# A change to a kernel

A Trainium2 kernel in raw Bass. Each change is traced through the code before it is run; then its result is given, and at the end why.

## The inputs

From the reference program:

~~~python
D_MODEL = 1024
BATCH = 1
SEQ = 1024
DEPTH = 2
DEC_BATCH = 8
DEC_SEQ = 8
PAST_LEN = 8192
PAGE_SIZE = 128
N_MIXERS = 2
N_ATT_LAYERS = (DEPTH + 1) // 2
N_DN_LAYERS = DEPTH // 2
EPS = 1e-6
N_HEADS = 8
HEAD_DIM = D_MODEL // N_HEADS
N_KV_HEADS = 2
GROUP = N_HEADS // N_KV_HEADS
ATT_WIDTH = N_HEADS * HEAD_DIM
IDX_HEADS = 8
IDX_DIM = 64
TOPK_MAX = 256
Q_BLOCK = 128
ATT_SIZES = (ATT_WIDTH, N_KV_HEADS * HEAD_DIM, N_KV_HEADS * HEAD_DIM, IDX_HEADS * IDX_DIM, IDX_DIM, IDX_HEADS, ATT_WIDTH)
ATT_IN = 2 * ATT_WIDTH + 2 * N_KV_HEADS * HEAD_DIM + IDX_HEADS * IDX_DIM + IDX_DIM + IDX_HEADS
DN_HEADS = 8
DN_DK = 128
DN_DV = 128
DN_WIDTH = DN_HEADS * DN_DV
CONV_W = 4
CONV_DIM = 2 * DN_HEADS * DN_DK + DN_WIDTH
CHUNK = 64
DN_IN = CONV_DIM + DN_WIDTH + 2 * DN_HEADS
kernel_name = 'dsa_gated_deltanet_hybrid_step'
_drawn_inputs = setup_inputs
def setup_inputs(seed: int = 0) -> dict:
    key = jax.random.key(seed)
    ks = jax.random.split(key, 24)
    n_pages = PAST_LEN // PAGE_SIZE
    n_pool = (5 * DEC_BATCH * n_pages) // 4
    def nrm(k, shape, scale=1.0):
        return scale * jax.random.normal(k, shape, jnp.float32)
    page_table = jax.random.permutation(ks[7], n_pool)[: DEC_BATCH * n_pages].reshape(DEC_BATCH, n_pages).astype(jnp.int32)
    dt = jnp.exp(jax.random.uniform(ks[20], (N_DN_LAYERS, DN_HEADS), jnp.float32, np.log(1e-3), np.log(1e-1)))
    return {
        'x_prompt': nrm(ks[0], (BATCH, SEQ, D_MODEL)),
        'x_sample': nrm(ks[1], (DEC_BATCH, DEC_SEQ, D_MODEL)),
        'cache_k': nrm(ks[2], (n_pool, PAGE_SIZE, N_ATT_LAYERS, N_KV_HEADS, HEAD_DIM)),
        'cache_v': nrm(ks[3], (n_pool, PAGE_SIZE, N_ATT_LAYERS, N_KV_HEADS, HEAD_DIM)),
        'cache_idx_k': nrm(ks[4], (n_pool, PAGE_SIZE, N_ATT_LAYERS, IDX_DIM)),
        'state_dn_S': nrm(ks[5], (DEC_BATCH, N_DN_LAYERS, DN_HEADS, DN_DK, DN_DV), 0.1),
        'state_dn_conv': nrm(ks[6], (DEC_BATCH, N_DN_LAYERS, CONV_W - 1, CONV_DIM)),
        'page_table': page_table,
        'att_norm': 1.0 + nrm(ks[8], (N_ATT_LAYERS, D_MODEL), 0.05),
        'att_w_in': nrm(ks[9], (N_ATT_LAYERS, D_MODEL, ATT_IN), D_MODEL ** -0.5),
        'att_q_gain': 1.0 + nrm(ks[10], (N_ATT_LAYERS, HEAD_DIM), 0.05),
        'att_k_gain': 1.0 + nrm(ks[11], (N_ATT_LAYERS, HEAD_DIM), 0.05),
        'att_ik_gain': 1.0 + nrm(ks[12], (N_ATT_LAYERS, IDX_DIM), 0.05),
        'att_w_out': nrm(ks[13], (N_ATT_LAYERS, ATT_WIDTH, D_MODEL), ATT_WIDTH ** -0.5),
        'dn_norm': 1.0 + nrm(ks[14], (N_DN_LAYERS, D_MODEL), 0.05),
        'dn_w_in': nrm(ks[15], (N_DN_LAYERS, D_MODEL, DN_IN), D_MODEL ** -0.5),
        'dn_conv_w': nrm(ks[16], (N_DN_LAYERS, CONV_W, CONV_DIM), CONV_W ** -0.5),
        'dn_A_log': jnp.log(jax.random.uniform(ks[17], (N_DN_LAYERS, DN_HEADS), jnp.float32, 1.0, 16.0)),
        'dn_dt_bias': dt + jnp.log(-jnp.expm1(-dt)),
        'dn_o_gain': 1.0 + nrm(ks[18], (N_DN_LAYERS, DN_DV), 0.05),
        'dn_w_out': nrm(ks[19], (N_DN_LAYERS, DN_WIDTH, D_MODEL), DN_WIDTH ** -0.5),
    }
def setup_inputs(seed=0):
    import zlib
    import numpy as np
    out = dict(_drawn_inputs(seed))
    spreads = {}
    factors = {'att_q_gain': 8.0}
    for name, (base, spread) in spreads.items():
        noise = np.random.default_rng([zlib.crc32(name.encode()), seed]).standard_normal(out[name].shape)
        drawn = base * np.exp(spread * noise) if base else spread * noise
        out[name] = __import__('jax').numpy.asarray(drawn.astype(out[name].dtype))
    for name, factor in factors.items():
        out[name] = (out[name] * factor).astype(out[name].dtype)
    return out
~~~

## The kernel

This version passes the check below. Parts that the changes do not touch are left out, as marked.

~~~python
from contextlib import ExitStack
import numpy as np
import concourse.bass as bass
from concourse import mybir
F32 = mybir.dt.float32
I32 = mybir.dt.int32
U32 = mybir.dt.uint32
ALU = mybir.AluOpType
ACT = mybir.ActivationFunctionType
AX = mybir.AxisListType
P = 128
DM = 1024
KT = DM // P
SEQ = 1024
NT = SEQ // P + 1
ROWS = NT * P
DB, DS = 8, 8
NS = DB * DS
PAST = 8192
PAGE = 128
NPG = PAST // PAGE
POOLN = 640
H, G, HD = 8, 2, 128
GRP = H // G
IH, ID = 8, 64
TOPK = 256
EPS = 1e-6
NB = SEQ // P
FREE = TOPK // P
KM = [P * i * (i + 1) // 2 for i in range(NB + 1)]
CONV = 3072
CW_TAPS = 4
BIG = 1e30
# ... lines 34 to 42 stand in the diff
WR = 3
KEYS, RPG = 16, 8
SEQ_ORDER = (0, 1, 4, 5, 2, 3, 6, 7)
NGI = PAST // (KEYS * P)
# ... lines 47 to 60 left out
def chain(eng, sem):
    n = [0]
    def link(ins):
        n[0] += 1
        ins.then_inc(sem, 1)
        eng.wait_ge(sem, n[0])
    return link
# ... lines 68 to 70 left out
    return [(h, a, cw) for h in range(IH) for a in range(0, w, cw)]
def prompt_topk(keep, junk, dve, link):
# ... lines 73 to 103 stand in the diff
        link(dve.scalar_tensor_tensor(same, upto, room[:, s:s + 1], same, ALU.is_le, ALU.mult))
# ... lines 105 to 116 stand in the diff
    NTRIO = NT // 3
    XR = 3
    NEW = DS // 2
    with ExitStack() as ctx:
        def sb(name, shape, dt=F32):
            return ctx.enter_context(nc.sbuf_tensor(name, shape, dt))
        def sem(name):
            return new_sem(nc, env, "ix_" + name)
# ... lines 125 to 129 left out
        junk = sb("junk_x", [P, DM])
# ... lines 131 to 136 left out
        topj = sb("junk_topk", [P, 2 * 4 * P])
# ... lines 138 to 144 left out
        mhalf = sb("mhalf", [P, 1])
        pti = sb("pt_int", [16, DB * NGI], I32)
        ptf = sb("pt_f", [16, DB * NGI])
# ... lines 148 to 156 left out
        ident, xnT, ikT, iw_nat, key_mask = (keep[k] for k in ("ident", "xnT", "ikT", "iw_nat", "key_mask"))
# ... lines 158 to 173 left out
        parts = [(i,) + q for i in range(FREE, NB) for q in parts_of(i)]
# ... lines 175 to 177 left out
        block = ctx.enter_context(nc.Block())
# ... lines 179 to 220 left out
        def _(pool):
# ... lines 222 to 225 left out
            def rms_x(n):
# ... lines 227 to 231 left out
                pool.tensor_tensor(rsx[:, par, :], msx[:, par, :], mhalf[:], ALU.pow).then_inc(rsx_ok, 1)
            def rms_ik(n):
# ... lines 234 to 238 left out
                pool.tensor_tensor(rsi[rows(n), par, :], msi[rows(n), par, :], mhalf[rows(n), :], ALU.pow).then_inc(rsi_ok, 1)
# ... lines 240 to 317 left out
        def _(act):
            def square_x(n):
# ... lines 320 to 325 left out
                act.activation(junk[:], x[:, n % XR, :], ACT.Square, accum_out=ssx[:, par, :]).then_inc(ssx_ok, 1)
# ... lines 327 to 332 left out
            def take_keys(n):
# ... lines 334 to 343 left out
                act.activation(junk_i[rows(n), :], ikr[rows(n), n % 2, :], ACT.Square, accum_out=ssi[rows(n), n % 2, :]).then_inc(ssi_ok, 1)
# ... lines 345 to 380 left out
        def _(dve):
            link = chain(dve, dch)
            toplink = env["topk_chain"]["link"] = chain(dve, env["topk_chain"]["sem"])
            topk = prompt_topk(keep, topj, dve, toplink)
# ... lines 385 to 414 left out
            dve.tensor_copy(ptf[:], pti[:]).then_inc(ptf_ok, 1)
# ... lines 416 to 460 left out
def sample_scores(nc, env):
    d, keep = env["dram"], env["keep"]
# ... lines 463 to 466 left out
    with ExitStack() as ctx:
        def sb(name, shape, dt=F32):
            return ctx.enter_context(nc.sbuf_tensor(name, shape, dt))
        def sem(name):
            return new_sem(nc, env, name)
# ... lines 472 to 478 stand in the diff
        ident, scores, bd, wred, ikn, kraw = (keep[k] for k in ("ident", "scores", "iq_blockdiag", "iw_reduce", "ik_new", "kraw"))
# ... lines 480 to 499 left out
        block = ctx.enter_context(nc.Block())
# ... lines 501 to 599 left out
def head_project(nc, env, between):
    d, keep = env["dram"], env["keep"]
    m, NC, ACC = NT, 5, 6
    QK = (H + G) * HD
    with ExitStack() as ctx:
        def sb(name, shape, dt=F32):
            return ctx.enter_context(nc.sbuf_tensor(name, shape, dt))
        def sem(name):
            return new_sem(nc, env, "hp_" + name)
# ... lines 609 to 612 left out
        gqc = sb("gq_col", [P, 1])
        raw = sb("raw", [P, 2, QK])
# ... lines 615 to 621 stand in the diff
        mhalf = sb("mhalf_h", [P, H + G])
        tpb = ctx.enter_context(nc.psum_tensor("tpb", [P, 2, 4, P], F32))
# ... lines 624 to 649 left out
        block = ctx.enter_context(nc.Block())
        @block.gpsimd
        def _(pool):
            link = chain(pool, pool_chain)
            link(pool.memset(mhalf[:], -0.5))
            def rms_heads(n):
# ... lines 656 to 662 left out
                pool.tensor_tensor(rsh[q, par, :], msh[q, par, :], mhalf[q, :], ALU.pow).then_inc(rsh_ok, 1)
                if n >= 1:
                    pool.wait_ge(rsh_ok, n + 1)
                    pool.tensor_scalar(keep["q_scale"][:, n - 1, :], rsh[:, par, 0:H], -1.0, None, ALU.mult).then_inc(qsc_ok, 1)
# ... lines 667 to 670 left out
        def _(sp):
# ... lines 672 to 674 left out
            def store(n):
# ... lines 676 to 679 left out
                sp.dma_start(d["k_all"][out, :], raw[q, par, DM:QK]).then_inc(st[par], 16)
# ... lines 681 to 687 left out
            def first_block():
# ... lines 689 to 692 left out
                sp.dma_start(blk["gate"][:, 0, :], d["gate_d"][row, :]).then_inc(first_gate, 16)
# ... lines 694 to 760 left out
        def _(act):
# ... lines 762 to 850 left out
                        squares(n)
            for u in range(3):
# ... lines 853 to 864 stand in the diff
                for h in range(0 if n == 0 else H, H + G):
                    r = raw[q, par, h * HD:(h + 1) * HD]
                    ins = dve.scalar_tensor_tensor(r, r, rsh[q, par, h:h + 1], (gqs if h < H else gk)[q, :], ALU.mult, ALU.mult)
                ins.then_inc(nat_ok, 1)
            def gate(n, c):
                q = rows(n)
                v = sgate[q, n % 2, (c - 3) * 512:(c - 2) * 512]
                dve.wait_ge(tanh_ok, gate_at[n, c])
                dve.scalar_tensor_tensor(v, v, 1.0, acc[q, at[n, c] % ACC, :], ALU.add, ALU.mult).then_inc(acc_rd, 1)
            def gate_samples():
                v = sgate[:, 0, 0:512]
                dve.wait_ge(tanh_ok, gate_at[0, 2])
                dve.scalar_tensor_tensor(v, v, 1.0, acc[:, at[0, 2] % ACC, :], ALU.add, ALU.mult).then_inc(acc_rd, 1)
# ... lines 878 to 895 stand in the diff
                gate(n, 3)
                gate(n, 4)
def selection_homes(home):
    rows, at = {}, 4224
    for name, parts, width, dt in (("idxf", P, TOPK, F32), ("pg2", P, TOPK, F32), ("phys2", P, 2 * TOPK, F32), ("pti", P, NPG // 2, I32), ("ptf", P, NPG // 2, F32),
                                   ("off", P, 1, F32), ("rv", NS, TOPK, F32), ("ri", NS, TOPK, F32), ("take", NS, TOPK, F32), ("key", NS, TOPK, F32),
                                   ("keyi", NS, TOPK, I32), ("pgi", NS, TOPK, I32), ("ofi", NS, TOPK, I32), ("pg", NS, TOPK, F32), ("of", NS, TOPK, F32), ("phys", NS, TOPK, F32)):
# ... lines 903 to 906 left out
def extraction(env, sem):
    keep = env["keep"]
    scores, top_v, top_i = keep["scores"], keep["top_v"], keep["top_i"]
    state = {}
    def run(dve, first, last):
        link = state.setdefault("link", chain(dve, sem))
# ... lines 913 to 922 left out
def prompt_attend(nc, env, between):
    d, keep = env["dram"], env["keep"]
    ident, kT, v_nat, key_mask, wo = (keep[k] for k in ("ident", "kT", "v_nat", "key_mask", "wo"))
    NH = NB * H
    LR = 3
    OG_AT, Y_AT, RES_AT = 3, 4, 5
    SQUARE_AT, NORM_AT = 3, 6
    with ExitStack() as ctx:
        def sb(name, shape, dt=F32):
            return ctx.enter_context(nc.sbuf_tensor(name, shape, dt))
        def sem(name):
            return new_sem(nc, env, name)
        q, gate, x, og = (keep["first_blk"][k] for k in ("q", "gate", "x", "og"))
        lm = sb("lm", [P, LR, SEQ])
        nmx = sb("nmx_blk", [P, H])
        rs = sb("rs_blk", [P, H])
        ri = sb("ri_blk", [P, H])
# ... lines 940 to 944 left out
        nxt, ss, rss = keep["dn_ahead"], keep["dn_ss"], keep["dn_rs"]
        mhalf = sb("mhalf_pa", [P, 1])
        x1_in, ss_ok, rs_ok, xn_ok = [env["stores"]["dx_in0"], env["stores"]["dx_in1"]], *(env["stores"][k] for k in ("dss_ok", "drs_ok", "dxn_ok"))
        gx_in = sem("gx_in")
        half_ok = sem("half_pa")
        once = env["stores"]["pa_once"]
        q_in, g_in, xb_in = ([s, sem(t)] for s, t in zip(env["first_blk"], ("q_in1", "g_in1", "xb_in1")))
# ... lines 952 to 954 left out
        exp_ok = sem("p_ok")
        tp_done = sem("tpb_done")
# ... lines 957 to 963 stand in the diff
        turns = []
        for s in range(NH + 1):
            i, h = divmod(s, H)
            if s + 2 < NH:
                uses.append(("l", s + 2))
            if (h == OG_AT and 1 <= i) or s == NH:
                turns.append(("og", i - 1 if s < NH else NB - 1))
# ... lines 971 to 982 left out
            return tp_at[t] + (2 if t[0] == "og" else (tiles(t[1]) + 3) // 4)
        block = ctx.enter_context(nc.Block())
        @block.sync
        def _(sp):
# ... lines 987 to 990 left out
            def load_gate(i):
                sp.dma_start(gate[:, i % 2, :], d["gate_d"][rows(i), :]).then_inc(g_in[i % 2], 16)
# ... lines 993 to 998 left out
            for i in range(NB):
# ... lines 1000 to 1006 stand in the diff
                if i + 2 < NB:
                    sp.wait_ge(y_out[i % 2], 16 * (i // 2 + 1))
                    load_x(i + 2)
                if i < 2:
                    sp.dma_start(nxt[:, i, :], d["y1_d"][rows(i), :]).then_inc(x1_in[i], 16)
                if i == NORM_AT - 2:
                    sp.wait_ge(ss_ok, 2)
                    sp.dma_start(nxt[:, 2, :], d["dn_norm"][0:1, :].partition_broadcast(P)).then_inc(gx_in, 16)
                    sp.dma_start(keep["w_z0"][:], d["dn_w_in"].rearrange("l (k p) n -> p (l k) n", p=P)[:, :, CONV:CONV + 512]).then_inc(env["stores"]["wz_in0"], 16)
            for u in range(2):
# ... lines 1017 to 1029 stand in the diff
                n = at[u]
                if n >= 2:
# ... lines 1032 to 1034 left out
            def logits(hc):
                i, h = divmod(hc, H)
# ... lines 1037 to 1051 left out
            def turn_probs(hc):
                pe.wait_ge(exp_ok, hc + 1)
                turn(("p", hc), lm[:, hc % LR, :], tiles(hc))
            def weigh(hc):
                g = hc % H // GRP
                pe.wait_ge(tp_evac, turned(("p", hc)))
                if hc >= 2:
                    pe.wait_ge(o_taken, hc - 1)
                for k in range(tiles(hc)):
                    ins = pe.matmul(ops[:, hc % 2, 0:HD], pT[:, hc % 2, k, :], v_nat[:, k + 1, g * HD:(g + 1) * HD],
# ... lines 1062 to 1068 stand in the diff
                pe.wait_ge(tp_evac, turned(("og", i)))
                if i == 0:
                    pe.wait_ge(once, 16)
                for a in range(0, DM, 512):
# ... lines 1073 to 1092 left out
        def _(act):
            def exps(hc):
                h, w = hc % H, tiles(hc) * P
                act.wait_ge(lm_ok, hc + 1)
                act.activation(lm[:, hc % LR, 0:w], lm[:, hc % LR, 0:w], ACT.Exp, bias=nmx[:, h:h + 1], scale=-1.0,
                               accum_out=rs[:, h:h + 1]).then_inc(exp_ok, 1)
# ... lines 1099 to 1109 left out
            def take_out(hc):
                i, h = divmod(hc, H)
                act.wait_ge(o_done, hc + 1)
                if i >= 2 and h == 0:
                    act.wait_ge(tp_done, turned(("og", i - 2)))
                act.copy(og[:, i % 2, h * HD:(h + 1) * HD], ops[:, hc % 2, 0:HD]).then_inc(o_taken, 1)
            exps(0)
            for hc in range(NH):
# ... lines 1118 to 1120 left out
                if i == SQUARE_AT and h in (6, 7):
# ... lines 1122 to 1125 left out
                    act.activation(nxt[:, 2, :], nxt[:, t, :], ACT.Square, accum_out=ss[:, t, :]).then_inc(ss_ok, 1)
# ... lines 1127 to 1135 left out
        def _(dve):
            link = chain(dve, dv)
            def masked(hc):
                i, h = divmod(hc, H)
# ... lines 1140 to 1142 left out
                    dve.wait_ge(tp_done, turned(("p", hc - LR)))
                if hc >= H:
# ... lines 1145 to 1159 stand in the diff
                dve.wait_ge(ring_done, at["y", i] + 1)
# ... lines 1161 to 1167 stand in the diff
            for hc in range(NH):
                i, h = divmod(hc, H)
                if hc + 2 < NH:
# ... lines 1171 to 1178 stand in the diff
                    dve.wait_ge(gx_in, 16)
                    dve.scalar_tensor_tensor(nxt[:, t, :], nxt[:, t, :], rss[:, t, :], nxt[:, 2, :], ALU.mult, ALU.mult).then_inc(xn_ok, 1)
                between(dve, NX_P + int((NX_B - NX_P) * ahead / total + 0.5), NX_P + int((NX_B - NX_P) * (ahead + span(hc)) / total + 0.5))
# ... lines 1182 to 1188 left out
        for n, (key, reader) in enumerate(uses):
# ... lines 1190 to 1201 left out
def dn_inputs(nc, env, between):
    d, keep = env["dram"], env["keep"]
# ... lines 1204 to 1206 left out
    with ExitStack() as ctx:
        def sb(name, shape, dt=F32):
            return ctx.enter_context(nc.sbuf_tensor(name, shape, dt))
        def sem(name):
            return new_sem(nc, env, name)
# ... lines 1212 to 1214 left out
        junk = sb("junk_dn", [P, DM])
# ... lines 1216 to 1219 left out
        ss, rs = keep["dn_ss"], keep["dn_rs"]
        mhalf = sb("mhalf_dn", [P, 1])
# ... lines 1222 to 1232 left out
        pch = sem("pool_chain_dn")
        w_in, cw_in = env["w_ch_in"], env["cw_in"]
        sel, sel_in, top_v, top_i = keep["sel"], env["sel_in"], keep["top_v"], keep["top_i"]
        block = ctx.enter_context(nc.Block())
        @block.sync
        def _(sp):
# ... lines 1239 to 1252 left out
            for n in range(NB):
                if n == 2:
                    sp.dma_start(sel["off"], d["c_parity"]).then_inc(sel_in, 16)
                    for b in range(DB):
                        for u in range(2):
                            sp.dma_start(sel["pti"][u * NS + b * DS:u * NS + (b + 1) * DS, :],
                                         d["page_table"][b:b + 1, u * NPG // 2:(u + 1) * NPG // 2].partition_broadcast(DS)).then_inc(sel_in, 16)
# ... lines 1260 to 1271 left out
        def _(pool):
            link = chain(pool, pch)
            link(pool.memset(mhalf[:], -0.5))
            def rms(n):
                pool.wait_ge(ss_ok, n + 1)
                link(pool.tensor_scalar(ss[:, n % 2, :], ss[:, n % 2, :], 1.0 / DM, EPS, ALU.mult, ALU.add))
                pool.tensor_tensor(rs[:, n % 2, :], ss[:, n % 2, :], mhalf[:], ALU.pow).then_inc(rs_ok, 1)
# ... lines 1279 to 1281 left out
            for n in range(NB):
# ... lines 1283 to 1287 left out
                pool.tensor_tensor(gz[:, n % 2, :].rearrange("p (h e) -> p h e", h=H), th[:, n % 2, :].rearrange("p (h e) -> p h e", h=H),
                                   go[:].unsqueeze(1).broadcast_to([P, H, HD]), ALU.mult).then_inc(gz_ok, 1)
# ... lines 1290 to 1320 left out
        def _(act):
            def square(n):
# ... lines 1323 to 1327 left out
                act.activation(junk[:], x[n % XR], ACT.Square, accum_out=ss[:, n % 2, :]).then_inc(ss_ok, 1)
# ... lines 1329 to 1346 left out
        def _(dve):
            link = chain(dve, env["sel_chain"])
            def merged():
                dve.wait_ge(sel_in, 16 * (1 + 2 * DB))
                link(dve.tensor_copy(sel["idxf"], top_i[:]))
                link(dve.tensor_scalar(sel["idxf"], sel["idxf"], 2.0, sel["off"], ALU.mult, ALU.add))
                link(dve.tensor_copy(sel["rv"], top_v[NS:P, ::-1]))
                link(dve.tensor_copy(sel["ri"], sel["idxf"][NS:P, ::-1]))
                link(dve.tensor_tensor(sel["take"], sel["idxf"][0:NS, :], sel["ri"], ALU.is_lt))
                link(dve.tensor_tensor(sel["key"], top_v[0:NS, :], sel["rv"], ALU.is_equal))
                link(dve.tensor_tensor(sel["take"], sel["take"], sel["key"], ALU.mult))
                link(dve.tensor_tensor(sel["key"], top_v[0:NS, :], sel["rv"], ALU.is_gt))
                link(dve.tensor_tensor(sel["take"], sel["take"], sel["key"], ALU.max))
                link(dve.tensor_tensor(sel["key"], sel["idxf"][0:NS, :], sel["ri"], ALU.subtract))
                link(dve.tensor_tensor(sel["key"], sel["key"], sel["take"], ALU.mult))
                link(dve.tensor_tensor(sel["key"], sel["key"], sel["ri"], ALU.add))
                link(dve.tensor_copy(sel["keyi"], sel["key"]))
                link(dve.tensor_scalar(sel["pgi"], sel["keyi"], 7, None, ALU.arith_shift_right))
                link(dve.tensor_scalar(sel["ofi"], sel["keyi"], 127, None, ALU.bitwise_and))
                link(dve.tensor_copy(sel["pg"], sel["pgi"]))
                dve.tensor_copy(sel["of"], sel["ofi"])
                dve.tensor_copy(sel["ptf"], sel["pti"])
                dve.tensor_copy(sel["pg2"][0:NS, :], sel["pg"])
                link(dve.tensor_scalar(sel["pg2"][NS:, :], sel["pg"], float(-NPG // 2), None, ALU.add))
# ... lines 1371 to 1386 stand in the diff
    top_v, top_i = keep["top_v"], keep["top_i"]
    w, cw_n, ba, al, dtb = (keep[k] for k in ("w_ch", "conv_w_nat", "ba", "a_log", "dt_bias"))
    beta, g_dec = keep["beta"][:, 1:, :], keep["g"][:, 1:, :]
    NCH = CONV // P
# ... lines 1391 to 1395 left out
    QUADS = NS // STRIPS
    DIAG = 32 + H
# ... lines 1398 to 1406 stand in the diff
        return t * QT + STRIPS * (i % STRIPS) + i // STRIPS
    weight = [1 + (QT + AHEAD <= j < NS) for j in range(NU)]
    def point(j):
        return FIRST + (LAST - FIRST) * sum(weight[:j]) // sum(weight)
# ... lines 1411 to 1413 left out
    with ExitStack() as ctx:
        def sb(name, shape, dt=F32):
            return ctx.enter_context(nc.sbuf_tensor(name, shape, dt))
        def sem(name):
            return new_sem(nc, env, name)
        t1 = sb("t1_g", [P, NB, H])
        t2 = sb("t2_g", [P, NB, H])
        xp = sb("x_pad", [P, 2, 3 + SEQ])
        tail = sb("tail", [P, 3, NCH])
        nb = sb("new_buf", [3 * NCH, P])
# ... lines 1424 to 1432 stand in the diff
        hit = keep["scores"][0:NS, 0:DS * TOPK].rearrange("p (s k) -> p s k", k=TOPK)
# ... lines 1434 to 1436 left out
        mask_s = sb("mask_s", [P, 4, TOPK])
# ... lines 1438 to 1455 left out
        rs = sb("rs", [P, 1])
# ... lines 1457 to 1465 left out
        cw_t, cw_ok, zero_ok, x_ok, tail_ok, tail_t, nb_ok, conv_ok, th_ok, silu_ok = (
            sem("ch_" + s) for s in ("cw_t", "cw_ok", "zero_ok", "x_ok", "tail_ok", "tail_t", "nb_ok", "conv_ok", "th_ok", "silu_ok"))
# ... lines 1468 to 1470 left out
        mk_in, phys_ok, row_t, row_ok, mask_done, mask_ok = (sem("sel_" + s) for s in ("mk_in", "phys_ok", "row_t", "row_ok", "mask_done", "mask_ok"))
# ... lines 1472 to 1476 left out
        block = ctx.enter_context(nc.Block())
# ... lines 1478 to 1480 left out
        def _(sp):
# ... lines 1482 to 1516 left out
            for s in st:
# ... lines 1518 to 1524 stand in the diff
                if j >= KR:
# ... lines 1526 to 1544 left out
        def _(pe):
# ... lines 1546 to 1552 left out
            def row_turns():
                pe.wait_ge(phys_ok, 1)
# ... lines 1555 to 1557 left out
            def mask(t):
# ... lines 1559 to 1561 left out
                pe.matmul(lgt[:, TOPK:TOPK + 32], eq[:, t, :], selb[:].rearrange("p a b -> p (a b)"), start=True, stop=True).then_inc(mask_done, 1)
# ... lines 1563 to 1591 left out
            def turn_probs(t):
# ... lines 1593 to 1599 left out
                pe.transpose(lgt[0:32, 256:256 + P], pr[:, TOPK:TOPK + 32], ident[:]).then_inc(pt_done, 1)
# ... lines 1601 to 1666 left out
        def _(act):
            def take_half(c, s):
                act.wait_ge(mm, 2 * c + s + 1)
                if s == 0:
                    act.wait_ge(zero_ok, 1)
                    if c >= 2:
                        act.wait_ge(conv_ok, c - 1)
                act.copy(xp[:, c % 2, 3 + s * 512:3 + (s + 1) * 512], acc[:, s, :]).then_inc(x_ok, 1)
                if s == 1:
                    act.wait_ge(x_ok, 2 * c + 2)
                    act.copy(tail[:, :, c], xp[:, c % 2, SEQ:]).then_inc(tail_ok, 1)
            def gate(c):
                act.wait_ge(conv_ok, c + 1)
                if c >= 1:
                    act.wait_ge(silu_ok, c)
                act.activation(th[:], y[:, c % YR, :], ACT.Tanh).then_inc(th_ok, 1)
# ... lines 1683 to 1696 left out
            def unit(j):
# ... lines 1698 to 1701 left out
                for t in range(NQT):
                    b = QT * (t + 1)
                    if j == b:
# ... lines 1705 to 1707 left out
                        act.activation(pr[:], lg[:], ACT.Exp, bias=mx[:], accum_out=rs[:]).then_inc(ex_ok, 1)
# ... lines 1709 to 1728 left out
        def _(dve):
# ... lines 1730 to 1746 left out
                ins.then_inc(conv_ok, 1)
            def gated_conv(c):
# ... lines 1749 to 1762 stand in the diff
                link(dve.tensor_tensor(phys, phys, phys2[0:NS, 0, :], ALU.add))
                dve.scalar_tensor_tensor(phys, phys, float(PAGE), of, ALU.mult, ALU.add).then_inc(phys_ok, 1)
# ... lines 1765 to 1775 left out
            def masks():
                dve.wait_ge(mk_in, 32)
                for t in range(NQT):
                    dve.wait_ge(mask_done, t + 1)
                    dve.tensor_copy(mask_s[:, t, :], lgt[:, 0:TOPK])
                    dve.tensor_tensor(mask_n[:, t, :], lgt[:, TOPK:TOPK + 32], cmn[:], ALU.add).then_inc(mask_ok, 1)
# ... lines 1782 to 1806 left out
            def normed(t):
                dve.wait_ge(ex_ok, t + 1)
                link(dve.reciprocal(rs[:], rs[:]))
                dve.tensor_scalar(pr[:], pr[:], rs[:], None, ALU.mult).then_inc(pr_ok, 1)
# ... lines 1811 to 1818 left out
            def gated(t):
                dve.wait_ge(ot_done, t + 1)
                for g in range(G):
                    hh = slice(g * GRP, (g + 1) * GRP)
                    ins = dve.tensor_tensor(og[:, hh, t * QT:(t + 1) * QT], op[:, t % 2, (2 + g) * HD:(3 + g) * HD].rearrange("p (q h) -> p h q", h=H)[:, hh, :],
                                            gT[:, hh, t * QT:(t + 1) * QT], ALU.mult)
                ins.then_inc(o_ok, 1)
# ... lines 1826 to 1839 left out
            def step_sizes():
                link(dve.tensor_tensor(t1[:], ba[:, :, H:], dtb[:].unsqueeze(1).broadcast_to([P, NB, H]), ALU.add))
                dve.scalar_tensor_tensor(t2[:], t1[:], -1.0, t1[:], ALU.mult, ALU.max).then_inc(gb, 1)
            def decays():
                dve.wait_ge(ga, 1)
                link(dve.tensor_scalar(beta, beta, 1.0, None, ALU.add))
                link(dve.reciprocal(beta, beta))
# ... lines 1847 to 1854 stand in the diff
                if c >= 1:
                    gated_conv(c - 1)
# ... lines 1857 to 1875 left out
def dn_sample(nc, env):
    d, keep = env["dram"], env["keep"]
    ident, cw = keep["ident"], keep["conv_w"]
    NCH = CONV // P
    SEG = CW_TAPS - 1 + DS
# ... lines 1881 to 1884 left out
    with ExitStack() as ctx:
        def sb(name, shape, dt=F32):
            return ctx.enter_context(nc.sbuf_tensor(name, shape, dt))
        def sem(name):
            return new_sem(nc, env, "sm_" + name)
# ... lines 1890 to 1900 left out
        ss = sb("ss_s", [NS, 1])
        rs = sb("rs_s", [P, 1])
        mhalf = sb("mhalf_s", [NS, 1])
# ... lines 1904 to 1908 left out
        xp = sb("x_pad_s", [P, NCH, DB, SEG])
# ... lines 1910 to 1914 left out
        junk = th[0:NS, :]
# ... lines 1916 to 1929 left out
        ga, gb, ach, dch, pch = (sem(s) for s in ("ga", "gb", "act_chain", "dve_chain", "pool_chain"))
        nb_out, front_in, q1_in, gy1_in, ss_in = (env["stores"][k] for k in ("nbs_out", "front_in", "q1_in", "gy1_in", "ss_in"))
        block = ctx.enter_context(nc.Block())
        wv = d["dn_w_in"].rearrange("l (k p) n -> p (l k) n", p=P)
        @block.sync
        def _(sp):
# ... lines 1936 to 1944 left out
            sp.dma_start(w_ba[:], wv[:, :, CONV + DM:CONV + DM + 16]).then_inc(wb_in, 16)
            for u in range(3, NR):
                load(u)
            sp.dma_start(wz[:], wv[:, :, CONV:CONV + DM]).then_inc(wz_in, 16)
# ... lines 1949 to 1965 left out
        def _(pool):
# ... lines 1967 to 1974 left out
            pool.tensor_tensor(rs[0:NS, :], ss[:], mhalf[:], ALU.pow).then_inc(rs_ok, 1)
            pool.wait_ge(rs_ok, 2)
            pool.tensor_scalar(rsh[:], rs[:], 0.5, None, ALU.mult).then_inc(rs_ok, 1)
# ... lines 1978 to 1986 left out
            for c in range(2):
                v = th[0:NS, c * 512:(c + 1) * 512].rearrange("p (h e) -> p h e", h=H // 2)
                pool.wait_ge(z_rd, c + 1)
                pool.tensor_tensor(v, v, go[:].unsqueeze(1).broadcast_to([NS, H // 2, HD]), ALU.mult).then_inc(gz_ok, 1)
# ... lines 1991 to 2083 left out
        def _(dve):
# ... lines 2085 to 2109 left out
            def gated(n):
                cs = slice(n * CG, (n + 1) * CG)
                dve.wait_ge(tanh_ok, n + 1)
                dve.scalar_tensor_tensor(y[:, cs, :], thc[:, cs, :], 1.0, y[:, cs, :], ALU.add, ALU.mult).then_inc(silu_ok, 1)
# ... lines 2114 to 2133 left out
def dn_scan(nc, env):
    d, keep = env["dram"], env["keep"]
# ... lines 2136 to 2138 left out
    with ExitStack() as ctx:
        def sb(name, shape, dt=F32):
            return ctx.enter_context(nc.sbuf_tensor(name, shape, dt))
        def sem(name):
            return new_sem(nc, env, "sc_" + name)
        wo = keep["home"][:].rearrange("p (h n) -> p h n", h=H)
        S = sb("S_p", [P, H, HD])
# ... lines 2146 to 2178 left out
        mhalf = sb("mhalf_o", [P, H])
# ... lines 2180 to 2191 left out
        wo_in, qs_ok, half_ok = sem("wo_in"), sem("qs_ok"), sem("half_ok")
# ... lines 2193 to 2202 left out
        sq_ok, ssr_ok, rso_ok, og_ok, kdm_ok, gsel_ok, s_zero = (
# ... lines 2204 to 2206 left out
        dch, pch = sem("dve_chain"), sem("pool_chain")
        def steps(n):
            return (1, 2) if n == 0 else (4, 5, 6)
        def last(n):
# ... lines 2211 to 2309 left out
        block = ctx.enter_context(nc.Block())
# ... lines 2311 to 2362 left out
        def _(pe):
# ... lines 2364 to 2408 left out
            def first(n):
# ... lines 2410 to 2672 left out
        def _(dve):
# ... lines 2674 to 2711 left out
            def first(n):
# ... lines 2713 to 2802 left out
            def gated(n):
                p = n % 2
                dve.wait_ge(rso_ok, n + 1)
                if n == 1:
                    dve.wait_ge(gy1_in, 32)
                if n >= 2:
                    dve.wait_ge(gz_in[p], loads(n))
                for h in range(H):
                    if h == HG:
                        ins.then_inc(half_ok, 1)
                    ins = dve.scalar_tensor_tensor(o[:, h, :], o[:, h, :], rso[:, h:h + 1], gz[p][:, h * HD:(h + 1) * HD], ALU.mult, ALU.mult)
                ins.then_inc(og_ok, 1)
                if n == NT - 1:
                    states(n)
# ... lines 2817 to 2842 left out
    q, hh = p // 8, p % 8
# ... lines 2844 to 2859 left out
def build(nc, d):
    with ExitStack() as ctx:
        def sb(name, shape, dt=F32, c=ctx):
            return c.enter_context(nc.sbuf_tensor(name, shape, dt))
        keep = {"ident": sb("ident", [P, P]), "beta": sb("beta", [P, NT, H]), "g": sb("g", [P, NT, H])}
# ... lines 2865 to 2867 left out
        env = {"dram": d, "keep": keep, "stores": stores, "sems": []}
        late = ctx.enter_context(ExitStack())
        for name, shape, dt in (("top_v", [P, TOPK], F32), ("top_i", [P, TOPK], U32), ("og_s", [P, H, NS], F32), ("kT_new", [P, G, NS], F32),
                                ("xnT", [P, KT, NS + SEQ], F32)):
            keep[name] = late.enter_context(nc.sbuf_tensor(name, shape, dt, side="right"))
        keep["xT"] = keep["xnT"][:, :, NS:]
        late_rows = ctx.enter_context(ExitStack())
# ... lines 2875 to 2882 stand in the diff
            env["wa_in"] = [new_sem(nc, env, f"wa_in{i}") for i in range(2)]
            extract = extraction(env, stores["extract"])
            with ExitStack() as index:
                for name, shape, dt in (("ikT", [P, NS + SEQ], F32), ("iw_nat", [P, NT, IH], F32), ("iq_blockdiag", [P, DB, 64], F32), ("iw_reduce", [P, DB // 2, 32], F32),
                                        ("ik_new", [P, DB, DS // 2], F32), ("idx_page", [P, DB, NGI], U32), ("kraw", [P, RING, KEYS, ID], F32)):
                    keep[name] = sb(name, shape, dt, index)
# ... lines 2889 to 2939 left out
    ins = {k: v for k, v in a.items() if k not in ("x_sample", "x_prompt")}
# ... lines 2941 to 2964 left out
~~~

## The check

Each version is built for the chip and then run in the instruction-level simulator with its race detector on. The run must end, and the outputs must be finite and agree with the reference within bounds. A version can fail by a data race, a semaphore race, a deadlock, NaN or inf, wrong values, a read of memory that it has not written, or a refusal by the build. The simulator fills memory that was never written with NaN and refuses most reads of bytes that still belong to an earlier tile.

## Change 1, to the kernel above

~~~diff
--- before.py
+++ after.py
@@ -34,9 +34,9 @@
 Q0, K0, V0 = 0, 1024, 1280
 IQ0, IK0, IW0, G0 = 1536, 2048, 2112, 2120
 ATT_IN = 3144
-PAIRS = ((2, 3), (4, 5), (6, 7))
-UNITS = 34
-TOPK_IN = {"index": (0, 4), "index_late": (4, 15), "sample_scores": (15, 52), "heads": (52, 66), "heads_late": (66, 102)}
+GROUPS = ((2, 3), (4, 5, 6, 7))
+SEARCH = [(group, k) for group in GROUPS for k in range(32 + len(group))]
+TOPK_IN = {"index": (0, 4), "index_late": (4, 15), "sample_scores": (15, 45), "heads": (45, 54), "heads_gate": (54, 55), "heads_late": (55, len(SEARCH))}
 NX = 3 * TOPK // 8
 NX_P, NX_B = 28, 70
 NX_C = 0
@@ -73,31 +73,36 @@
     def block(i):
         return keep["key_mask"][:, KM[i]:KM[i + 1]]
     cnt, rej, cand, room = (keep[k] for k in ("bs_cnt", "bs_rej", "bs_cand", "bs_room"))
-    def count(pair, op, thr):
+    def count(group, op, thr):
         a = 0
-        for s, i in enumerate(pair):
+        for s, i in enumerate(group):
             w = (i + 1) * P
+            if s == 3:
+                link(ins)
+                a = 0
             ins = dve.tensor_scalar(junk[:, a:a + w], block(i), thr(s), 0.0, op, ALU.add, accum_out=cnt[:, s:s + 1])
             a += w
         link(ins)
     def value(s):
         return cand[:, s:s + 1].bitcast(F32)
-    def bit(pair, k):
+    def bit(group, k):
+        m = slice(0, len(group))
         if k == 0:
-            count(pair, ALU.is_ge, lambda s: 0.0)
-            link(dve.tensor_scalar(rej[:], cnt[:], float(TOPK), -1.0, ALU.is_lt, ALU.mult))
-            link(dve.tensor_scalar(cand[:], rej[:], 1 << 30, None, ALU.bitwise_xor))
+            count(group, ALU.is_ge, lambda s: 0.0)
+            link(dve.tensor_scalar(rej[:, m], cnt[:, m], float(TOPK), -1.0, ALU.is_lt, ALU.mult))
+            link(dve.tensor_scalar(cand[:, m], rej[:, m], 1 << 30, None, ALU.bitwise_xor))
         else:
             b = 31 - k
-            count(pair, ALU.is_ge, value)
-            link(dve.tensor_scalar(rej[:], cnt[:], float(TOPK), float(1 << b), ALU.is_lt, ALU.mult))
+            count(group, ALU.is_ge, value)
+            link(dve.tensor_scalar(rej[:, m], cnt[:, m], float(TOPK), float(1 << b), ALU.is_lt, ALU.mult))
             nxt = 1 << (b - 1) if b else 0
-            link(dve.scalar_tensor_tensor(cand[:], cand[:], nxt, rej[:], ALU.bitwise_xor, ALU.bitwise_xor))
-    def choose(pair, s):
+            link(dve.scalar_tensor_tensor(cand[:, m], cand[:, m], nxt, rej[:, m], ALU.bitwise_xor, ALU.bitwise_xor))
+    def choose(group, s):
+        m = slice(0, len(group))
         if s == 0:
-            count(pair, ALU.is_gt, value)
-            link(dve.tensor_scalar(room[:], cnt[:], -1.0, float(TOPK), ALU.mult, ALU.add))
-        v, w = block(pair[s]), (pair[s] + 1) * P
+            count(group, ALU.is_gt, value)
+            link(dve.tensor_scalar(room[:, m], cnt[:, m], -1.0, float(TOPK), ALU.mult, ALU.add))
+        v, w = block(group[s]), (group[s] + 1) * P
         same, upto = junk[:, 0:w], junk[:, w:2 * w]
         link(dve.tensor_scalar(same, v, value(s), None, ALU.is_equal))
         link(dve.tensor_tensor_scan(upto, same, same, 0.0, ALU.add, ALU.bypass))
@@ -105,12 +110,11 @@
         link(dve.scalar_tensor_tensor(v, v, value(s), same, ALU.is_gt, ALU.add))
         link(dve.tensor_scalar(v, v, -1.0, BIG, ALU.add, ALU.mult))
     def run(first, last):
-        for n in range(first, min(last, len(PAIRS) * UNITS)):
-            pair, k = PAIRS[n // UNITS], n % UNITS
+        for group, k in SEARCH[first:last]:
             if k < 32:
-                bit(pair, k)
+                bit(group, k)
             else:
-                choose(pair, k - 32)
+                choose(group, k - 32)
     return run
 def index_project(nc, env):
     d, keep = env["dram"], env["keep"]
@@ -472,7 +476,7 @@
         cmn = sb("new_causal", [P, NEW])
         kTs = sb("kTs", [P, 4, CW])
         rl = sb("relu_s", [P, RB, 2, CW])
-        junk = sb("junk_topk_s", [P, 2 * 8 * P])
+        junk = sb("junk_topk_s", [P, 18 * P])
         tps = ctx.enter_context(nc.psum_tensor("tps", [P, 2, 4, P], F32))
         sps = ctx.enter_context(nc.psum_tensor("sps", [P, 2, 2, CW], F32))
         rps = ctx.enter_context(nc.psum_tensor("rps", [P, 2, CW], F32))
@@ -615,7 +619,7 @@
         sq = sb("sq", [P, (H + G) // 2, HD])
         sgate = sb("sgate", [P, 2, DM])
         qTb = sb("qTb", [P, H, P])
-        junk = sb("junk_topk_h", [P, 2 * 8 * P])
+        junk = sb("junk_topk_h", [P, 18 * P])
         ssh = sb("ssh", [P, 2, H + G])
         msh = sb("msh", [P, 2, H + G])
         rsh = sb("rsh", [P, 2, H + G])
@@ -853,12 +857,12 @@
                 evac(m - 1, u)
         @block.vector
         def _(dve):
+            topk = prompt_topk(keep, junk, dve, env["topk_chain"]["link"])
+            topk(*TOPK_IN["heads"])
             dve.wait_ge(const_in, 48)
             dve.tensor_scalar(gqc[:], gqc[:], HD ** -0.5, None, ALU.mult)
             dve.tensor_scalar(gqs[:], gq[:], HD ** -0.5, None, ALU.mult).then_inc(gains_ok, 1)
             dve.wait_ge(gains_ok, 1)
-            topk = prompt_topk(keep, junk, dve, env["topk_chain"]["link"])
-            topk(*TOPK_IN["heads"])
             def norms(n):
                 q, par = rows(n), n % 2
                 dve.wait_ge(rsh_ok, n + 1)
@@ -878,18 +882,22 @@
             norms(0)
             norms(1)
             gate_samples()
-            for c in (3, 4):
-                gate(1, c)
-            parts, (u0, u1) = 2 * (m - 3), TOPK_IN["heads_late"]
-            search = 2 * (u1 - u0)
+            gate(1, 3)
+            topk(*TOPK_IN["heads_gate"])
+            gate(1, 4)
+            parts, (u0, u1) = 2 * (m - 3) + 1, TOPK_IN["heads_late"]
+            share = [1 if SEARCH[n][1] < 32 else 2 for n in range(u0, u1)] + [1] * NX_P
+            due = [sum(share[:n]) * parts // sum(share) for n in range(len(share))]
             def beside(k):
-                a, e = ((search + 3 * NX_P) * q // parts for q in (k, k + 1))
-                topk(u0 + min(a, search) // 2, u0 + min(e, search) // 2)
-                between(dve, max(a - search, 0) // 3, max(e - search, 0) // 3)
+                search = [u0 + n for n in range(u1 - u0) if due[n] == k]
+                rounds = [n for n in range(NX_P) if due[u1 - u0 + n] == k]
+                if search:
+                    topk(search[0], search[-1] + 1)
+                if rounds:
+                    between(dve, rounds[0], rounds[-1] + 1)
             for n in range(2, m):
                 k = 2 * (n - 2)
-                if n < m - 1:
-                    beside(k)
+                beside(k)
                 norms(n)
                 if n < m - 1:
                     beside(k + 1)
@@ -957,7 +965,9 @@
         tp_evac = sem("tpb_evac")
         o_done = sem("ob_done")
         o_taken = sem("ob_taken")
-        og_ok = sem("og_ok")
+        og_ok, og_last, ri_ok = sem("og_ok"), sem("og_last"), sem("ri_ok")
+        pch = sem("pool_chain_pa")
+        LAST_HALF = 2 * NB - 1
         y_out = [env["stores"][f"y1_out{u}"] for u in range(2)]
         dv = sem("dve_chain_pa")
         uses = [("l", 0), ("l", 1)]
@@ -1000,7 +1010,7 @@
                 if i + 2 < NB:
                     sp.wait_ge(ring_done, at["l", i * H + H - 1] + 1)
                     load_q(i + 2)
-                    sp.wait_ge(og_ok, (i + 1) * H)
+                    sp.wait_ge(og_ok, 2 * (i + 1))
                     load_gate(i + 2)
                 sp.wait_ge(y_ok, i + 1)
                 sp.dma_start(d["y1_d"][(i + 1) * P:(i + 2) * P, :], x[:, i % 2, :]).then_inc(y_out[i % 2], 16)
@@ -1017,13 +1027,28 @@
                 sp.wait_ge(y_out[u], 16 * (NB // 2))
         @block.gpsimd
         def _(pool):
-            pool.memset(mhalf[:], -0.5).then_inc(half_ok, 1)
-            pool.wait_ge(half_ok, 1)
-            for t in range(2):
+            link = chain(pool, pch)
+            link(pool.memset(mhalf[:], -0.5))
+            def gated(k):
+                i, u = divmod(k, 2)
+                hh = slice(4 * u, 4 * u + 4)
+                v = og[:, i % 2, 512 * u:512 * (u + 1)]
+                if u == 0:
+                    pool.wait_ge(g_in[i % 2], 16 * (i // 2 + 1))
+                pool.wait_ge(o_taken, 4 * k + 4)
+                link(pool.tensor_tensor(v, v, gate[:, i % 2, 512 * u:512 * (u + 1)], ALU.mult))
+                pool.wait_ge(ri_ok, k + 1)
+                v = v.rearrange("p (h e) -> p h e", e=HD)
+                pool.tensor_tensor(v, v, ri[:, hh].unsqueeze(2).broadcast_to([P, 4, HD]), ALU.mult).then_inc(og_ok, 1)
+            def rms(t):
                 pool.wait_ge(ss_ok, t + 1)
-                pool.tensor_scalar(ss[:, t, :], ss[:, t, :], 1.0 / DM, EPS, ALU.mult, ALU.add).then_inc(half_ok, 1)
-                pool.wait_ge(half_ok, t + 2)
+                link(pool.tensor_scalar(ss[:, t, :], ss[:, t, :], 1.0 / DM, EPS, ALU.mult, ALU.add))
                 pool.tensor_tensor(rss[:, t, :], ss[:, t, :], mhalf[:], ALU.pow).then_inc(rs_ok, 1)
+            for k in range(LAST_HALF):
+                gated(k)
+                if k == 2 * SQUARE_AT + 2:
+                    rms(0)
+                    rms(1)
         @block.tensor
         def _(pe):
             def claim(u):
@@ -1062,7 +1087,9 @@
                                     start=(k == 0), stop=(k == tiles(hc) - 1))
                 ins.then_inc(o_done, 1)
             def turn_out(i):
-                pe.wait_ge(og_ok, (i + 1) * H)
+                pe.wait_ge(og_ok, min(2 * (i + 1), LAST_HALF))
+                if i == NB - 1:
+                    pe.wait_ge(og_last, 4)
                 turn(("og", i), og[:, i % 2, :], H)
             def out_proj(i):
                 dst = claim(("y", i))
@@ -1145,15 +1172,22 @@
                     dve.wait_ge(exp_ok, hc - H + 1)
                 dve.tensor_tensor_reduce(lm[:, hc % LR, 0:w], ring[:, at["l", hc] % 2, 0:w], key_mask[:, KM[i]:KM[i] + w],
                                          keep["q_scale"][:, i, h:h + 1], 3e38, ALU.add, ALU.min, nmx[:, h:h + 1]).then_inc(lm_ok, 1)
+            def inverse(k):
+                u = k % 2
+                dve.wait_ge(exp_ok, 4 * k + 4)
+                if k >= 2:
+                    dve.wait_ge(og_ok, k - 1)
+                dve.reciprocal(ri[:, 4 * u:4 * u + 4], rs[:, 4 * u:4 * u + 4]).then_inc(ri_ok, 1)
             def normed(hc):
                 i, h = divmod(hc, H)
-                if h == 0:
+                if hc == 4 * LAST_HALF:
+                    dve.wait_ge(og_ok, LAST_HALF - 1)
                     dve.wait_ge(g_in[i % 2], 16 * (i // 2 + 1))
                 dve.wait_ge(exp_ok, hc + 1)
                 link(dve.reciprocal(ri[:, h:h + 1], rs[:, h:h + 1]))
                 dve.wait_ge(o_taken, hc + 1)
                 dve.scalar_tensor_tensor(og[:, i % 2, h * HD:(h + 1) * HD], og[:, i % 2, h * HD:(h + 1) * HD], ri[:, h:h + 1],
-                                         gate[:, i % 2, h * HD:(h + 1) * HD], ALU.mult, ALU.mult).then_inc(og_ok, 1)
+                                         gate[:, i % 2, h * HD:(h + 1) * HD], ALU.mult, ALU.mult).then_inc(og_last, 1)
             def residual(i):
                 xv = x[:, i % 2, :]
                 dve.wait_ge(xb_in[i % 2], 16 * (i // 2 + 1))
@@ -1161,7 +1195,7 @@
                 dve.tensor_tensor(xv, xv, ring[:, at["y", i] % 2, :], ALU.add).then_inc(y_ok, 1)
             def span(hc):
                 i, h = divmod(hc, H)
-                return (0.55 * (i + 1) if i >= 3 else 0.0) + (24.75 if i >= 1 and h == Y_AT else 0.0)
+                return (0.5 * i + 0.28 if i >= 3 else 0.0) + (13.9 if i >= 1 and h == Y_AT else 0.0)
             total, ahead = sum(span(hc) for hc in range(NH)), 0.0
             masked(0)
             masked(1)
@@ -1171,8 +1205,10 @@
                     masked(hc + 2)
                 if i >= 1 and h == RES_AT:
                     residual(i - 1)
-                if hc >= 2:
+                if hc - 2 >= 4 * LAST_HALF:
                     normed(hc - 2)
+                elif hc >= 2 and (hc - 2) % 4 == 3:
+                    inverse((hc - 2) // 4)
                 if i == NORM_AT and h in (6, 7):
                     t = h - 6
                     dve.wait_ge(rs_ok, t + 1)
@@ -1371,16 +1407,34 @@
             def norm(n):
                 dve.wait_ge(rs_ok, n + 1)
                 dve.scalar_tensor_tensor(x[n % XR], x[n % XR], rs[:, n % 2, :], gx, ALU.mult, ALU.mult).then_inc(xn_ok, 1)
+            def rounds(k):
+                a, e = (NX_B + (NX - NX_B) * q // (2 * NB - 2) for q in (k, k + 1))
+                between(dve, a, e)
             for n in range(NB):
+                if n < NB - 1:
+                    rounds(2 * n)
                 if n + 2 < NB:
                     norm(n + 2)
-                between(dve, NX_B + (NX - NX_C - NX_B) * min(n, NB - 1) // (NB - 1), NX_B + (NX - NX_C - NX_B) * min(n + 1, NB - 1) // (NB - 1))
+                if n < NB - 1:
+                    rounds(2 * n + 1)
+                else:
+                    merged()
                 dve.wait_ge(th_ok, 2 * n + 2)
                 for c in range(2):
                     v = th[:, n % 2, c * 512:(c + 1) * 512]
                     ins = dve.scalar_tensor_tensor(v, v, 1.0, acc[:, 3 * (n % 2) + c, :], ALU.add, ALU.mult)
                 ins.then_inc(z_rd, 1)
-            merged()
+            page_rows(keep, sel, dve, link, 0)
+def page_rows(keep, sel, dve, link, u):
+    found = keep["scores"][:, 0:NPG // 4 * TOPK].rearrange("p (g k) -> p g k", k=TOPK)
+    phys2 = sel["phys2"].rearrange("p (u k) -> p u k", u=2)
+    for g in range(NPG // 4):
+        n = u * NPG // 4 + g
+        ins = dve.tensor_scalar(found[:, g, :], sel["pg2"], float(n), sel["ptf"][:, n:n + 1], ALU.is_equal, ALU.mult)
+    link(ins)
+    for g in (8, 4, 2):
+        link(dve.tensor_tensor(found[:, 0:g, :], found[:, 0:g, :], found[:, g:2 * g, :], ALU.add))
+    link(dve.tensor_tensor(phys2[:, u, :], found[:, 0, :], found[:, 1, :], ALU.add))
 def conv_attend(nc, env, between):
     d, keep = env["dram"], env["keep"]
     ident, xT, kTn, cw, og = (keep[k] for k in ("ident", "xT", "kT_new", "conv_w", "og_s"))
@@ -1398,9 +1452,9 @@
     PROBS, WEIGH, OUT, AHEAD = 2, 4, 2, 4
     NU = NS + QT + WEIGH + OUT
     POINTS = 4 * NCH
-    FIRST = 14
+    FIRST = 10
     LAST = POINTS - 4
-    ROWS_AT, MASKS_AT = 9, 13
+    ROWS_AT, MASKS_AT = 6, 13
     GATES_AT = 4
     def query(j):
         t, i = divmod(j, QT)
@@ -1424,9 +1478,8 @@
         y = sb("y_ch", [P, YR, SEQ])
         th = sb("th_ch", [P, SEQ])
         sel = keep["sel"]
-        key, of, phys, pg2, ptf = (sel[k] for k in ("key", "of", "phys", "pg2", "ptf"))
+        key, of, phys = (sel[k] for k in ("key", "of", "phys"))
         phys2 = sel["phys2"].rearrange("p (u k) -> p u k", u=2)
-        found = keep["scores"][:, 0:NPG // 4 * TOPK].rearrange("p (g k) -> p g k", k=TOPK)
         bias = sb("slot_bias", [NS, TOPK])
         seln = sb("sel_new", [NS, DS])
         selb = sb("sel_bias", [NS, 4, DS])
@@ -1518,7 +1571,8 @@
                 sp.wait_ge(s, 16 * NCH // YR)
         @block.gpsimd
         def _(pool):
-            pool.memset(xp[:], 0.0).then_inc(zero_ok, 1)
+            pool.memset(xp[:, :, 0:CW_TAPS - 1], 0.0).then_inc(zero_ok, 1)
+            pool.wait_ge(phys_ok, 1)
             pool.memset(qpad[:], 0.0)
             pool.memset(ppad[:], 0.0).then_inc(pad_ok, 1)
             def keys(j):
@@ -1749,14 +1803,6 @@
                 yv = y[:, c % YR, :]
                 dve.wait_ge(th_ok, c + 1)
                 dve.scalar_tensor_tensor(yv, th[:], 1.0, yv, ALU.add, ALU.mult).then_inc(silu_ok, 1)
-            def page_rows(u):
-                for g in range(NPG // 4):
-                    n = u * NPG // 4 + g
-                    ins = dve.tensor_scalar(found[:, g, :], pg2, float(n), ptf[:, n:n + 1], ALU.is_equal, ALU.mult)
-                link(ins)
-                for g in (8, 4, 2):
-                    link(dve.tensor_tensor(found[:, 0:g, :], found[:, 0:g, :], found[:, g:2 * g, :], ALU.add))
-                link(dve.tensor_tensor(phys2[:, u, :], found[:, 0, :], found[:, 1, :], ALU.add))
             def rows():
                 link(dve.tensor_tensor(phys2[:, 0, :], phys2[:, 0, :], phys2[:, 1, :], ALU.add))
                 link(dve.tensor_copy(phys, phys2[NS:, 0, :]))
@@ -1847,8 +1893,7 @@
                 dve.wait_ge(ga, 2)
                 link(dve.scalar_tensor_tensor(t1[:], t1[:], 0.0, t2[:], ALU.max, ALU.add))
                 dve.scalar_tensor_tensor(g_dec, t1[:], -1.0, al[:].unsqueeze(1).broadcast_to([P, NB, H]), ALU.mult, ALU.mult)
-            page_rows(0)
-            page_rows(1)
+            page_rows(keep, sel, dve, link, 1)
             rows()
             for c in range(NCH):
                 attend(4 * c, 4 * c + 2)
@@ -2875,8 +2920,8 @@
         keep["scores"] = late_rows.enter_context(nc.sbuf_tensor("scores", [P, PAST // 2 + DS // 2], F32, side="right"))
         with ExitStack() as att:
             for name, shape, dt in (("kT", [P, G, SEQ], F32), ("v_nat", [P, NT, G * HD], F32),
-                                    ("key_mask", [P, KM[NB]], F32), ("bs_cnt", [P, 2], F32),
-                                    ("bs_rej", [P, 2], I32), ("bs_cand", [P, 2], I32), ("bs_room", [P, 2], F32), ("q_scale", [P, NB, H], F32)):
+                                    ("key_mask", [P, KM[NB]], F32), ("bs_cnt", [P, 4], F32),
+                                    ("bs_rej", [P, 4], I32), ("bs_cand", [P, 4], I32), ("bs_room", [P, 4], F32), ("q_scale", [P, NB, H], F32)):
                 keep[name] = sb(name, shape, dt, att)
             env["topk_chain"] = {"sem": new_sem(nc, env, "topk_chain")}
             env["k_in"] = [new_sem(nc, env, f"k_in{i}") for i in range(RING)]
~~~

### Trace

1. The diff, in order.
 - Constants: `GROUPS`, `SEARCH` (34 + 36 = 70 units) and new `TOPK_IN` ranges.
 - `prompt_topk`: groups of up to four, a link and `a = 0` at `s == 3`, column slices `m`.
 - `junk_topk_s` and `junk_topk_h`: 16P to 18P.
 - `head_project` vector stream: search moved ahead of `const_in`, new `heads_gate`, `beside` over 13 parts.
 - `prompt_attend`: `og_ok` per half block on gpsimd; new `og_last`, `ri_ok`, `pch`; `inverse`; changed `span`.
 - `dn_inputs`: rounds split over 14 parts, `merged()` earlier, `page_rows` 0 moved in.
 - `conv_attend`: `FIRST` 14 to 10, `ROWS_AT` 9 to 6, `MASKS_AT` still 13; smaller memset of `xp`; a `phys_ok` wait on gpsimd.
 - `bs_*` tiles: 2 to 4 columns.

2. Does the four-member count fit its scratch? For (4,5,6,7), members 0 to 2 take 5P + 6P + 7P = 18P. Member 3 then links on the third instruction and writes 0 to 8P. `choose` needs 2w = 16P. In the index phase units 0 to 14 belong to group (2,3): 3P + 4P = 7P of `topj`'s 8P. `choose(…,3)` uses `room` and `cand` column 3, present in the widened tiles. At k = 0 `rej[:, m]` and `cand[:, m]` are written for all four columns before any `value(s)`, so nothing stale is read.

3. Are all units run once? The ranges are 0-4-15-45-54-55-70. Units 55 to 69 are k = 21 to 35: eleven shares of 1 and four of 2, then 28 rounds of 1, a sum of 47. `due` is below 13 everywhere and never decreases. The loop calls `beside` with 0, 1 … 10, 11 for n = 2 to 7 and 12 for n = 8. All fifteen units and 28 rounds are issued in order.

4. Does early `topk` in `head_project` rely on the removed position? It reads `key_mask`, `bs_*` and its own `junk`, not `gq`. The gains still precede `norms(0)` by `dve.wait_ge(gains_ok, 1)`.

5. `prompt_attend`, half k = 0: gpsimd waits for `g_in[0]` at 16 and `o_taken` at 4, multiplies by gate, links, waits `ri_ok` 1, multiplies by `ri`, raises `og_ok` to 1. `inverse(0)` is issued at hc = 5 after `exp_ok` 4. Middle, k = 8: `inverse(8)` waits `og_ok` 7, so half 6, which read the same `ri` columns, is finished. Last half on gpsimd, k = 14: `inverse(14)` at hc = 61. `normed(60)` at hc = 62 waits `og_ok` 14, covering half 13's read of `ri[:, 4:8]`.

6. Can `exps` overwrite `rs` before `inverse` reads it? `exps(4k+8)` waits `lm_ok` 4k+9, from `masked(4k+8)` issued at hc = 4k+6. `inverse(k)` precedes it at 4k+5 on the vector queue, which the Trainium skill's PSUM page calls strict FIFO. An increment by `masked` thus follows the read.

7. Gate and `og` reuse: `sp.wait_ge(og_ok, 2 * (i + 1))` runs only for i up to 5, a maximum of 12 of 15. `turn_out(7)` waits for 15 and `og_last` 4; it needs four `normed` calls. Two are issued in the loop (hc 62, 63); the tail lies in left-out lines that the diff does not alter. `rms(0)`, `rms(1)` follow half 8, near hc = 37; `rs_ok` is first wanted at hc = 54. No cycle appears. The gpsimd operands are all SBUF, legal for that engine.

8. `dn_inputs`: `rounds` 0 to 13 goes from 70 to 96. `merged()` comes after the seventh iteration's gate. `page_rows(…, 0)` writes `scores` columns 0 to 4095 after `merged`'s links, when extraction is finished, and leaves `phys2[:, 0, :]`. `ptf` columns 0 to 15 and `pg2` precede it under the last link of `merged`. `phys2[:, 1, :]` is still made in the next block before `rows()`. Whether other tiles share those home bytes in the last iteration is left out.

9. `conv_attend` memset: columns 0 to 2 are zeroed; `take_half` writes 3 to 1026 in two halves; `tail` reads 1024 to 1026. Everything is written. Does the new gpsimd wait loop back? `phys_ok` comes from `page_rows` 1 and `rows()`, ahead of the loop over `c` in the vector stream, with no wait on `pad_ok` in the printed part.

10. The schedule points. The weights total 86 + 44 = 130 and `LAST` is 92. The new `point(j)` is 10 + 82·sum//130: units 0 and 1 at 10, 2 and 3 at 11, 4 at 12, 5 and 6 at 13, 16 at 20. Under the old 14, unit 0 followed `MASKS_AT = 13`; now units 0 to 4 precede it. `ROWS_AT = 6` still precedes unit 0.

11. Does that order matter? `masks()` reads `lgt[:, 0:TOPK]` and `lgt[:, TOPK:TOPK + 32]` after `mask_done`; the tensor side writes them with `start=True`. In units, `turn_probs` also writes `lgt[0:32, 256:256 + P]`. `act.activation(pr[:], lg[:], …)` runs at j == 16(t+1), so the sixteen queries' logits are gathered in units 0 to 15 of tile 0, and `mask_s` has the shape of `lgt[:, 0:TOPK]`. The name and shape point to the same bank for accumulating logits.

12. If so, the bank is first borrowed for four masks and then given to the logits. A first logits matmul must then be ordered after the vector engine's last mask read, naturally a wait on `mask_ok`. In the new tensor stream that matmul stands at point 10, while mask 0 is issued at 13: tensor waits for `mask_ok`, vector waits for `mask_done`, and neither moves. Without such a wait, `first_mm` at point 13 clears the `has_written` bits and overwrites partial sums, as the Trainium skill's PSUM page says. The unit bodies (lines 1563 to 1591) are left out, so the target bank and wait are not proved.

13. Weighing: the search, the halves of `og`, `page_rows` and the memset close by printed lines. The remaining risk is units 0 to 4 now standing before the masks that borrow `lgt`. The likely consequence is a cycle between `mask_ok` and `mask_done`; lost partial logits rank second. The forecast leans to a hang, with much doubt because the unit lines are hidden.

Verdict before the run: it deadlocks (chance of passing: 47 in 100).

### Result

The version passed the check. It also gave the right result on a Trainium2 chip.

## Why change 1 passed

A near version failed with a data race:

~~~text
RaceCondition: Single-core race (core 0)
WRITE(junk_topk) without proper synchronization with prior op WRITE(junk_topk) which is DVE instruction #77, but this WRITE is only synchronized with DVE instructions through #76.
Prior Instruction I-1323 : DVE TensorScalarPtr wait:S[topk_chain]>=3 out=[dt.float32@junk_topk_set:[[1024, 128], [1, 384]], dt.float32@bs_cnt_set:[[4, 128], [1, 1]]] in=[dt.float32@key_mask_set+384:[[4608, 128], [1, 384]], 0, 0] op0=AluOpType.is_ge reverse0=False op1=AluOpType.add reverse1=False apply_transpose=False is_tensor_scalar_addr=False is_scalar_tensor_tensor=False is_tensor_tensor_scan=False negate_second_output=False 
[cut]
~~~

From that version to this one:

~~~diff
--- before.py
+++ after.py
@@ -75,6 +75,12 @@
     cnt, rej, cand, room = (keep[k] for k in ("bs_cnt", "bs_rej", "bs_cand", "bs_room"))
     def count(group, op, thr):
+        a = 0
         for s, i in enumerate(group):
-            ins = dve.tensor_scalar(junk[:, 0:(i + 1) * P], block(i), thr(s), 0.0, op, ALU.add, accum_out=cnt[:, s:s + 1])
+            w = (i + 1) * P
+            if s == 3:
+                link(ins)
+                a = 0
+            ins = dve.tensor_scalar(junk[:, a:a + w], block(i), thr(s), 0.0, op, ALU.add, accum_out=cnt[:, s:s + 1])
+            a += w
         link(ins)
     def value(s):
@@ -471,5 +477,5 @@
         kTs = sb("kTs", [P, 4, CW])
         rl = sb("relu_s", [P, RB, 2, CW])
-        junk = sb("junk_topk_s", [P, 2 * 8 * P])
+        junk = sb("junk_topk_s", [P, 18 * P])
         tps = ctx.enter_context(nc.psum_tensor("tps", [P, 2, 4, P], F32))
         sps = ctx.enter_context(nc.psum_tensor("sps", [P, 2, 2, CW], F32))
@@ -614,5 +620,5 @@
         sgate = sb("sgate", [P, 2, DM])
         qTb = sb("qTb", [P, H, P])
-        junk = sb("junk_topk_h", [P, 2 * 8 * P])
+        junk = sb("junk_topk_h", [P, 18 * P])
         ssh = sb("ssh", [P, 2, H + G])
         msh = sb("msh", [P, 2, H + G])
~~~

The likeliest place to break was the scratch of `count`. Each `tensor_scalar` there writes a full-width output nobody reads into `junk`, and in the near version only the last instruction of a group is linked. The race detector wants two DVE writes of the same bytes ordered, here by a semaphore wait, even though both are on one engine.

The near version wrote every member from column 0: `junk[:, 0:(i + 1) * P]`. For group (2,3) the first count wrote columns 0 to 383, the second 0 to 511. The prior instruction in the message has that first shape, `[1, 384]` with `bs_cnt` column 0, and waits for `topk_chain` at 3; the message says the later write is ordered only through DVE #76, not #77. The later instruction is cut off; likely it is the second member's count.

The passing version steps `a += w`, so (2,3) uses 0 to 383 and 384 to 895. For (4,5,6,7) the first three fill 18P = 2304 columns, which is why both later scratch tiles grew to `18 * P`. The fourth, 8P wide, restarts at 0, and `if s == 3: link(ins)` makes the engine wait on the third. DVE completes in order there, so the first two are covered too. The rule comes from the message; the lines satisfy it.

The trace in hindsight. Steps 11 to 13 went wrong; step 10's points are right. Step 12 built a cycle on a `mask_ok` wait before "a first logits matmul", and step 11 on "The name and shape point to the same bank", though no printed line puts that wait before unit 0 or gathers a tile's logits in the bank early. The printed part of the scalar stream's `unit` reads `lg`, with `if j == b:` and `b = QT * (t + 1)`, so the first printed reading falls at j = 16, which step 10 itself puts at point 20, after `MASKS_AT = 13`. An unprinted wait should not have carried the verdict.

Step 2 asked only whether the counts fit the scratch, and computed the right extents (18P, then 0 to 8P). It never said that disjoint columns and the extra link are what keep the writes from racing, which is where the near version failed.

Step 6 holds by its last sentence: `lm_ok` is an increment of a later DVE instruction on an in-order engine, and `exps` waits for it. The message is about the other case, two DVE writes with no semaphore wait between them.

To carry over. When several unlinked instructions on the vector engine write a throwaway output, compute each one's column range: they must be disjoint, or a wait or an explicit drain must stand between those that overlap, since it is such an overlap that the race detector's message here reports.
